# A change to a kernel

A Trainium2 kernel in Tile for eight cores. Each change is traced through the code before it is run; then its result is given, and at the end why.

## The reference

~~~python
import math
import jax, jax.numpy as jnp
from jax import lax
import numpy as np
D_MODEL = 2048
BATCH = 1
SEQ = 256
DEPTH = 1
EPS = 1e-6
CHUNK = 128
A_GROUPS = 8
A_WIDTH = 1024
A_GROUP_DIM = A_WIDTH // A_GROUPS
B_WIDTH = 1024
SHORT_CONV = 3
ATTN_HEADS = 8
ATTN_HEAD_DIM = 128
C_WIDTH = ATTN_HEADS * ATTN_HEAD_DIM
IDX_HEADS = 16
IDX_HEAD_DIM = 64
TOPK_MAX = 256
Q_BLOCK = 128
NUM_BUCKETS = 32
MAX_DISTANCE = 128
NEG_INF = -1e30
SECTION_SIZES = (
    A_WIDTH, A_WIDTH, A_WIDTH,
    B_WIDTH, B_WIDTH, B_WIDTH, B_WIDTH,
    C_WIDTH, C_WIDTH, C_WIDTH, C_WIDTH,
    IDX_HEADS * IDX_HEAD_DIM, IDX_HEAD_DIM, IDX_HEADS,
    D_MODEL, D_MODEL, D_MODEL,
)
IN_COLS = 18512
kernel_name = "hybrid_gated_sgu_shortconv_dsa"
def rmsnorm(x, g):
    xf = x.astype(jnp.float32)
    y = xf * lax.rsqrt(jnp.mean(xf * xf, axis=-1, keepdims=True) + EPS)
    return (y * g.astype(jnp.float32)).astype(x.dtype)
def t5_bucket(dist):
    n = jnp.maximum(dist, 0)
    max_exact = NUM_BUCKETS // 2
    nf = jnp.maximum(n, 1).astype(jnp.float32)
    large = max_exact + (jnp.log(nf / max_exact) / math.log(MAX_DISTANCE / max_exact)
                         * (NUM_BUCKETS - max_exact)).astype(jnp.int32)
    large = jnp.minimum(large, NUM_BUCKETS - 1)
    return jnp.where(n < max_exact, n, large)
def split_columns(p):
    outs = []
    off = 0
    for size in SECTION_SIZES:
        outs.append(p[..., off:off + size])
        off += size
    return outs
def spatial_gating(u, v, ws, bias):
    b_, L, _ = v.shape
    n_chunks = L // CHUNK
    mask = jnp.tril(jnp.ones((CHUNK, CHUNK), dtype=bool))
    ws = jnp.where(mask[None], ws, jnp.zeros_like(ws))
    v5 = v.reshape(b_, n_chunks, CHUNK, A_GROUPS, A_GROUP_DIM)
    mixed = jnp.einsum('gts,bnsgc->bntgc', ws, v5) + bias.T[None, None, :, :, None]
    return u * mixed.reshape(b_, L, A_WIDTH)
def short_gated_conv(gate_b, gate_c, x_in, conv_w):
    cx = gate_c * x_in
    conv = lax.conv_general_dilated(
        cx, conv_w[:, None, :].astype(cx.dtype), window_strides=(1,),
        padding=[(SHORT_CONV - 1, 0)], dimension_numbers=('NWC', 'WIO', 'NWC'),
        feature_group_count=B_WIDTH)
    return gate_b * conv
def dsa_attention(q, k, v, iq, ik, iw, rel_bias, topk):
    b_, L, _ = q.shape
    nb = L // Q_BLOCK
    qb_all = q.reshape(b_, nb, Q_BLOCK, ATTN_HEADS, ATTN_HEAD_DIM).swapaxes(0, 1)
    iq_all = iq.reshape(b_, nb, Q_BLOCK, IDX_HEADS, IDX_HEAD_DIM).swapaxes(0, 1)
    iw_all = (iw * (IDX_HEADS ** -0.5 * IDX_HEAD_DIM ** -0.5)).reshape(
        b_, nb, Q_BLOCK, IDX_HEADS).swapaxes(0, 1)
    k4 = k.reshape(b_, L, ATTN_HEADS, ATTN_HEAD_DIM)
    v4 = v.reshape(b_, L, ATTN_HEADS, ATTN_HEAD_DIM)
    key_pos = jnp.arange(L, dtype=jnp.int32)
    starts = jnp.arange(nb, dtype=jnp.int32) * Q_BLOCK
    scale = ATTN_HEAD_DIM ** -0.5
    gather = jax.vmap(lambda tb, ib: tb[ib])
    def block(args):
        qb, iqb, iwb, start = args
        qpos = start + jnp.arange(Q_BLOCK, dtype=jnp.int32)
        rel = jax.nn.relu(jnp.einsum('bqhd,bsd->bqsh', iqb, ik))
        score = jnp.einsum('bqsh,bqh->bqs', rel, iwb).astype(jnp.float32)
        causal = key_pos[None, None, :] <= qpos[None, :, None]
        score = jnp.where(causal, score, NEG_INF)
        _, idx = lax.top_k(score, topk)
        k_sel = gather(k4, idx)
        v_sel = gather(v4, idx)
        dist = qpos[None, :, None] - idx
        bias = rel_bias[t5_bucket(dist)].astype(jnp.float32)
        logits = jnp.einsum('bqhd,bqkhd->bqhk', qb, k_sel).astype(jnp.float32) * scale
        logits = logits + jnp.transpose(bias, (0, 1, 3, 2))
        logits = jnp.where((dist >= 0)[:, :, None, :], logits, NEG_INF)
        p = jax.nn.softmax(logits, axis=-1)
        return jnp.einsum('bqhk,bqkhd->bqhd', p.astype(v_sel.dtype), v_sel)
    out = lax.map(block, (qb_all, iq_all, iw_all, starts))
    return out.swapaxes(0, 1).reshape(b_, L, C_WIDTH)
def setup_float32(seed: int = 0) -> dict:
    key = jax.random.key(0)
    ks = jax.random.split(key, 14)
    f32 = jnp.float32
    nrm = lambda k, shape, s: jax.random.normal(k, shape, f32) * s
    return {
        "x": nrm(ks[0], (BATCH, SEQ, D_MODEL), 1.0),
        "norm_g": 1.0 + nrm(ks[1], (DEPTH, D_MODEL), 0.02),
        "w_in": nrm(ks[2], (DEPTH, D_MODEL, IN_COLS), D_MODEL ** -0.5),
        "a_ws": nrm(ks[3], (DEPTH, A_GROUPS, CHUNK, CHUNK), CHUNK ** -0.5),
        "a_b": 1.0 + nrm(ks[4], (DEPTH, A_GROUPS, CHUNK), 0.1),
        "b_conv": nrm(ks[5], (DEPTH, SHORT_CONV, B_WIDTH), SHORT_CONV ** -0.5),
        "p_a": nrm(ks[6], (DEPTH, A_WIDTH, D_MODEL), A_WIDTH ** -0.5),
        "p_b": nrm(ks[7], (DEPTH, B_WIDTH, D_MODEL), B_WIDTH ** -0.5),
        "p_c": nrm(ks[8], (DEPTH, C_WIDTH, D_MODEL), C_WIDTH ** -0.5),
        "w_o": nrm(ks[9], (DEPTH, D_MODEL, D_MODEL), D_MODEL ** -0.5),
        "rel_bias": nrm(ks[10], (NUM_BUCKETS, ATTN_HEADS), 0.5),
        "final_g": 1.0 + nrm(ks[11], (D_MODEL,), 0.02),
    }
def reference_float32(x, norm_g, w_in, a_ws, a_b, b_conv, p_a, p_b, p_c, w_o, rel_bias, final_g):
    L = x.shape[1]
    topk = min(TOPK_MAX, L // 4)
    for l in range(DEPTH):
        h = rmsnorm(x, norm_g[l])
        proj = jnp.einsum('bsd,de->bse', h, w_in[l])
        (a_u, a_v, a_z, b_bg, b_cg, b_x, b_z, c_q, c_k, c_v, c_z,
         i_q, i_k, i_w, g_a, g_b, g_c) = split_columns(proj)
        y_a = spatial_gating(a_u, a_v, a_ws[l], a_b[l]) * jax.nn.silu(a_z)
        y_b = short_gated_conv(b_bg, b_cg, b_x, b_conv[l]) * jax.nn.silu(b_z)
        y_c = dsa_attention(c_q, c_k, c_v, i_q, i_k, i_w, rel_bias, topk) * jax.nn.silu(c_z)
        m = (jax.nn.sigmoid(g_a) * (y_a @ p_a[l])
             + jax.nn.sigmoid(g_b) * (y_b @ p_b[l])
             + jax.nn.sigmoid(g_c) * (y_c @ p_c[l]))
        x = x + m @ w_o[l]
    return rmsnorm(x, final_g)
_drawn_inputs = setup_float32
def setup_float32(seed=0):
    import zlib
    import numpy as np
    out = dict(_drawn_inputs(seed))
    spreads = {}
    factors = {'norm_g': 3.01, 'final_g': 8.444, 'a_b': 5.079, 'rel_bias': 4.338}
    for name, (base, spread) in spreads.items():
        noise = np.random.default_rng([zlib.crc32(name.encode()), seed]).standard_normal(out[name].shape)
        drawn = base * np.exp(spread * noise) if base else spread * noise
        out[name] = __import__('jax').numpy.asarray(drawn.astype(out[name].dtype))
    for name, factor in factors.items():
        out[name] = (out[name] * factor).astype(out[name].dtype)
    return out
def setup_inputs():
    return {k: jnp.asarray(v).astype(jnp.bfloat16) for k, v in setup_float32(0).items()}
def reference(**inputs):
    out = reference_float32(**{k: v.astype(jnp.float32) for k, v in inputs.items()})
    return jax.tree.map(lambda v: v.astype(jnp.bfloat16), out)
~~~

## The kernel

This version passes the check below.

~~~python
import math
import ml_dtypes
import numpy as np
from concourse import bass, mybir
from concourse.libnrt import PhysicalAddress, get_dma_mask_from_physical, logical_to_physical_core_id
ALL = ("core_a", "core_b", "hbm")
BF = mybir.dt.bfloat16
F32 = mybir.dt.float32
ACT = mybir.ActivationFunctionType
ALU = mybir.AluOpType
AX = mybir.AxisListType
NEG = -1e30
GONE = -3e38
EVEN = (11264, 8192, 1024, 0, 2048, 6144)
ODD = (7168, 10240, 9216, 5120, 4096, 3072)
AHEAD = 10
EARLY = 20
LATE = 42
GATES = (12368, 14416, 16464)
def input_shard_spec():
    return {
        "a_ws": (None, ALL, None, None),
        "a_b": (None, ALL, None),
        "b_conv": (None, None, ALL),
        "p_a": (None, None, ALL),
        "p_b": (None, None, ALL),
        "p_c": (None, None, ALL),
        "w_o": (None, None, ALL),
        "rel_bias": (None, ALL),
        "final_g": (ALL,),
    }
def bf(a):
    return np.ascontiguousarray(np.asarray(a, dtype=np.float32).astype(ml_dtypes.bfloat16))
def bias_runs():
    n = 255 - np.arange(256)
    nf = np.maximum(n, 1).astype(np.float32)
    large = 16 + (np.log(nf / np.float32(16)) / np.float32(math.log(8.0)) * np.float32(16)).astype(np.int32)
    bucket = np.where(n < 16, n, np.minimum(large, 31))
    edges = [0] + [i for i in range(1, 256) if bucket[i] != bucket[i - 1]] + [256]
    return [(lo, hi, int(bucket[lo])) for lo, hi in zip(edges, edges[1:]) if bucket[lo] >= 16]
def consts():
    causal = np.where(np.arange(256)[None, :] <= np.arange(256)[:, None], 0.0, NEG)
    return bf(causal)
def send_pair(tc, cc, recv, src, dst):
    for arm in tc.SwitchCoreId([mybir.EngineType.Pool], n=128):
        base = arm.logical - arm.logical % 8
        me = arm.logical % 8
        phys = tuple(logical_to_physical_core_id(base + r, arm.node_id_4, trn_type="TRN2") for r in range(8))
        par = me & 1
        pa = PhysicalAddress.from_phys(phys[me ^ 1])
        m = get_dma_mask_from_physical(arm.pa.phys, phys[me ^ 1])
        cc.remote_dma_fused([bass.RemoteDMATransfer(dma_engine_mask=m, srcs=[src[:, 1 - par]], dsts=[bass.Dst(dst[:, par], rid=pa.rid, pnc=pa.pnc, write_sem=recv.sem)])])
    cc.wait_inc(recv, 16, acquire=[dst[:]])
class Stream:
    def __init__(self, nc, early, pool, sources, late):
        self.late = late
        self.early = early
        self.nc, self.pool, self.sources, self.tiles = nc, pool, sources, []
    def load(self, last):
        while len(self.tiles) <= min(last, len(self.sources) - 1):
            if len(self.tiles) < LATE:
                pool, name = (self.early, "e") if len(self.tiles) < EARLY else (self.pool, "w")
                t = pool.tile([128, 4, 256], BF, name=name)
            else:
                t = self.late.tile([128, 8, 256], BF, name=f"late{len(self.tiles) - LATE}")
            self.nc.sync.dma_start(out=t[:], in_=self.sources[len(self.tiles)])
            self.tiles.append(t)
    def get(self, i):
        self.load(i + (AHEAD if i >= EARLY else AHEAD - 4))
        return self.tiles[i]
def send_first(tc, cc, messages):
    for arm in tc.SwitchCoreId([mybir.EngineType.Pool], n=128):
        base = arm.logical - arm.logical % 8
        me = arm.logical % 8
        first = logical_to_physical_core_id(base, arm.node_id_4, trn_type="TRN2")
        pa = PhysicalAddress.from_phys(first)
        m = get_dma_mask_from_physical(arm.pa.phys, first)
        for recv, src, dst in messages:
            cc.remote_dma_fused([bass.RemoteDMATransfer(dma_engine_mask=m, srcs=[src], dsts=[bass.Dst(dst[:, me, 0:src.shape[1]], rid=pa.rid, pnc=pa.pnc, write_sem=recv.sem)])])
        if me == 0:
            for recv, src, dst in messages:
                cc.wait_inc(recv, 96, acquire=[dst[:]])
def kernel(tc, ins, outs):
    nc = tc.nc
    x, out = ins["x"][0], outs[0][0]
    w_in = ins["w_in"][0].rearrange("(k p) c -> p k c", p=128)
    causal_np = consts()
    causal_d = nc.inline_tensor(causal_np, name="causal_d")
    scratch = nc.dram_tensor("bias_rows", [23, 512], BF)
    with tc.sbuf_pool(name="sb", bufs=1) as sb, tc.sbuf_pool(name="we", bufs=7) as we, tc.sbuf_pool(name="wp", bufs=11) as wp, tc.sbuf_pool(name="lp", bufs=1) as lp, \
            tc.psum_pool(name="acc", bufs=3) as acc, tc.psum_pool(name="trp", bufs=2) as trp, tc.psum_pool(name="att", bufs=3) as att:
        def T(shape, dt, name):
            return sb.tile(shape, dt, name=name)
        rik = T([64, 8, 32], BF, "rik")
        rq = T([128, 8, 2, 32], BF, "rq")
        r1 = T([128, 2, 3, 256], BF, "r1")
        r2 = T([128, 2, 2, 256], BF, "r2")
        r3 = T([128, 2, 1, 256], BF, "r3")
        rk = T([80, 8, 32], F32, "rk")
        rmask = T([32, 8, 256], BF, "rmask")
        yall = [T([128, 8, 256], BF, f"yall{i}") for i in range(3)]
        mall = [T([128, 8, 128], BF, f"mall{i}") for i in range(4)]
        fin = [T([128, 8, 132], F32, f"fin{i}") for i in range(2)]
        fsq = T([128, 8, 3], F32, "fsq")
        g1 = T([128, 2, 3, 256], BF, "g1")
        g2 = T([128, 2, 2, 256], BF, "g2")
        g3 = T([128, 2, 1, 256], BF, "g3")
        wi_own = T([128, 2, 80], BF, "wi_own")
        xn = T([128, 4, 2, 512], BF, "xn")
        def load_x(eng, b):
            eng.dma_start(out=xn[:, b], in_=x[:, 512 * b:512 * b + 512].rearrange("(h p) c -> p h c", p=128))
        ident_t = T([128, 128], BF, "ident")
        ident = ident_t[:]
        rows = T([16, 128], BF, "rows")
        tapb = T([128, 3], BF, "tapb")
        load_x(nc.sync, 0)
        load_x(nc.scalar, 1)
        nc.scalar.dma_start(out=rows[:], in_=ins["norm_g"][0].rearrange("(k p) -> k p", p=128))
        nc.gpsimd.memset(ident, 0.0)
        nc.gpsimd.affine_select(out=ident, in_=ident, pattern=[[-1, 128]], compare_op=ALU.not_equal, fill=1.0, base=0, channel_multiplier=1)
        sel = T([128, 4, 128], BF, "sel")
        nc.gpsimd.memset(sel[:], 0.0)
        nc.gpsimd.affine_select(out=sel[:].rearrange("p g (a j) -> p g a j", a=4), in_=sel[:].rearrange("p g (a j) -> p g a j", a=4), pattern=[[-1, 4], [-4, 4], [0, 32]], compare_op=ALU.not_equal, fill=1.0, base=-64, channel_multiplier=1)
        zeros = T([128, 512], BF, "zeros")
        nc.vector.memset(zeros[:], 0.0)
        frow = T([23, 512], BF, "frow")
        nc.vector.memset(frow[:, 256:512], NEG)
        warm = T([128, 8], F32, "warm")
        nc.vector.memset(warm[:], 0.0)
        nc.scalar.activation(out=warm[:, 0:1], in_=warm[:, 1:2], func=ACT.Tanh)
        pid = nc.sync.partition_id()
        par = pid % 2
        def pair_cols(j):
            return EVEN[j] + 128 * pid + par * (ODD[j] - EVEN[j] - 128)
        pieces = []
        for col in [pair_cols(j) for j in range(6)] + [g + 256 * pid for g in GATES]:
            pieces += [w_in[:, 4 * b:4 * b + 4, bass.ds(col, 256)] for b in range(4)]
        pieces[0:8] = [pieces[4 * n + b] for b in range(4) for n in range(2)]
        for name in ("p_a", "p_c", "p_b"):
            v = ins[name][0].rearrange("(r p) c -> p r c", p=128)
            pieces += [v[:, 4 * b:4 * b + 4, :] for b in range(2)]
        v = ins["w_o"][0].rearrange("(r p) c -> p r c", p=128)
        pieces += [v[:, 8 * b:8 * b + 8, :] for b in range(2)]
        st_ = Stream(nc, we, wp, pieces, lp)
        st_.load(1)
        load_x(nc.sync, 2)
        st_.load(3)
        load_x(nc.sync, 3)
        st_.load(4)
        rb = T([23, 32], BF, "rb")
        nc.sync.dma_start(out=rb[:], in_=ins["rel_bias"].rearrange("b o -> o b").to_broadcast([23, 32]))
        st_.load(5)
        nc.sync.dma_start(out=wi_own[:], in_=w_in[:, bass.ds(2 * pid, 2), 12288:12368])
        st_.load(6)
        fold = T([128, 128], BF, "fold")
        nc.vector.memset(fold[:], 0.0)
        eye32 = fold[:, 0:32]
        with nc.allow_low_precision(reason="each sum has one term that is not zero"):
            nc.vector.tensor_reduce(out=eye32, in_=ident.rearrange("p (g j) -> p j g", g=4), axis=AX.X, op=ALU.add)
        for i in range(2):
            nc.vector.memset(fin[i][:], 0.0)
        nc.vector.memset(fin[0][:, 0, 130:131], 1e-6)
        nc.vector.memset(fsq[:], 0.0)
        nc.vector.memset(fsq[:, 0, 2:3], 1e-6)
        causal = T([32, 256], BF, "causal")
        ws = T([128, 128], BF, "ws")
        ab = T([128, 128], BF, "ab")
        with tc.manual_schedule(), tc.collective(replica_groups=[list(range(8))], shared_outs=[t[:] for t in (rik, rq, r1, r2, r3, rk, rmask, *yall, *mall, *fin, fsq)], sems=15) as cc:
            s = cc.sems
            def gather(dst, src, sem):
                cc.remote_dma_broadcast_einops(dst, src, remote_sem=sem, repeat="R p f -> S p R f")
                cc.wait_inc(sem, 16, acquire=[dst])
            ppid = nc.gpsimd.partition_id()
            idle = att.tile([128, 512], F32, name="at")
            for i in range(5):
                nc.tensor.matmul(idle[:], lhsT=zeros[:, 0:128], rhs=zeros[:], start=True, stop=True)
            ones = T([128, 128], mybir.dt.float32r, "ones")
            nc.gpsimd.memset(ones[:].bitcast(F32), 1.0)
            mhalf = T([128, 2], F32, "mhalf")
            nc.gpsimd.memset(mhalf[:], -0.5)
            iwT = T([128, 32], BF, "iwT")
            dg = T([128, 4, 32], F32, "dg")
            iq = T([128, 2, 2, 4, 32], BF, "iq")
            for t in (iwT, iq):
                nc.gpsimd.memset(t[:], 0.0)
            xT = T([128, 16, 256], BF, "xT")
            ss = T([128, 2, 4], F32, "ss")
            junk = T([128, 512], BF, "junk")
            junk2 = T([128, 512], BF, "junk2")
            ps0, ps1 = [acc.tile([128, 2, 256], F32, name="ps") for _ in range(2)]
            def transposes(b):
                pool, name = ((trp, "tp"), (att, "at"))[b % 2]
                tiles = [pool.tile([128, 4, 256], BF, name=name) for _ in range(2)]
                for kk in range(4):
                    for h in range(2):
                        nc.tensor.transpose(tiles[kk % 2][:, kk // 2, 128 * h:128 * h + 128], xn[:, b, h, 128 * kk:128 * kk + 128], ident)
                return tiles
            def scaled(b, tiles):
                for kk in range(4):
                    k = 4 * b + kk
                    if kk % 2:
                        nc.scalar.activation(out=xT[:, k, :], in_=tiles[1][:, kk // 2, :], func=ACT.Copy, scale=gcol[:, k:k + 1])
                    else:
                        nc.vector.tensor_scalar(out=xT[:, k, :], in0=tiles[0][:, kk // 2, :], scalar1=gcol[:, k:k + 1], scalar2=None, op0=ALU.mult)
            def squares(b):
                nc.scalar.activation(out=junk[:], in_=xn[:, b, 0, :], func=ACT.Square, accum_out=ss[:, 0, b:b + 1])
                nc.vector.scalar_tensor_tensor(out=junk2[:], in0=xn[:, b, 1, :], scalar=1.0, in1=xn[:, b, 1, :], op0=ALU.mult, op1=ALU.mult, accum_out=ss[:, 1, b:b + 1])
            def part(ps, base, b, lo=0, hi=4):
                w = st_.get(base + b)
                for kk in range(lo, hi):
                    k = 4 * b + kk
                    for h in range(2):
                        nc.tensor.matmul(ps[:, h, :], lhsT=w[:, kk, 128 * h:128 * h + 128], rhs=xT[:, k, :], start=k == 0 and h == 0, stop=k == 15 and h == 1)
            t0 = transposes(0)
            gp = att.tile([128, 4, 256], BF, name="at")
            nc.tensor.transpose(gp[:, 0, 0:16], rows[0:16, :], ident[0:16, 0:16])
            gcol = T([128, 16], F32, "gcol")
            nc.vector.tensor_copy(out=gcol[:], in_=gp[:, 0, 0:16])
            scaled(0, t0)
            scaled(1, transposes(1))
            squares(0)
            squares(1)
            def both(b):
                part(ps0, b, b)
                part(ps1, b + 1, b)
            both(0)
            scaled(2, transposes(2))
            squares(2)
            both(1)
            squares(3)
            scaled(3, transposes(3))
            both(2)
            part(ps0, 3, 3, 0, 2)
            s2 = T([128, 2], F32, "s2")
            nc.vector.tensor_reduce(out=s2[:], in_=ss[:], axis=AX.X, op=ALU.add)
            nc.vector.tensor_scalar(out=s2[:], in0=s2[:], scalar1=1.0 / 2048, scalar2=1e-6, op0=ALU.mult, op1=ALU.add)
            rstd = T([128, 2], F32, "rstd")
            nc.gpsimd.tensor_tensor(out=rstd[:], in0=s2[:], in1=mhalf[:], op=ALU.pow)
            xk = T([128, 2, 256], BF, "xk")
            nc.gpsimd.tensor_copy(out=xk[:], in_=xT[:, bass.ds(ppid * 2, 2), :])
            xown = T([128, 2, 256], BF, "xown")
            nc.gpsimd.tensor_copy(out=xown[:], in_=xn[:, bass.ds(ppid // 2, 1), :, bass.ds((ppid % 2) * 256, 256)].rearrange("p o h c -> p (o h) c"))
            nc.sync.dma_start(out=causal[:], in_=causal_d[bass.ds(pid * 32, 32), :])
            nc.sync.dma_start(out=ws[:], in_=ins["a_ws"][0, 0])
            diag = T([128, 2, 128], mybir.dt.float32r, "diag")
            rp = att.tile([128, 512], F32, name="at")
            for h in range(2):
                nc.vector.tensor_scalar(out=diag[:, h, :], in0=ident, scalar1=rstd[:, h:h + 1], scalar2=None, op0=ALU.mult)
            nc.tensor.matmul(rp[:, 0:256], lhsT=ones[:], rhs=diag[:].rearrange("p h q -> p (h q)"), start=True, stop=True)
            rbc = T([128, 256], F32, "rbc")
            nc.scalar.activation(out=rbc[:], in_=rp[:, 0:256], func=ACT.Copy)
            rbc2 = rbc[:].unsqueeze(1).to_broadcast([128, 2, 256])
            def evac(dst, ps):
                nc.vector.tensor_tensor(out=dst, in0=ps, in1=rbc2, op=ALU.mult)
            nc.sync.dma_start(out=tapb[:], in_=ins["b_conv"][0].rearrange("t c -> c t"))
            kp = att.tile([128, 512], F32, name="at")
            for k in range(2):
                nc.tensor.matmul(kp[0:80, 0:256], lhsT=wi_own[:, k, :], rhs=xk[:, k, :], start=k == 0, stop=k == 1)
            kpart = T([80, 256], F32, "kpart")
            nc.scalar.activation(out=kpart[:], in_=kp[0:80, 0:256], func=ACT.Copy)
            cc.remote_dma_broadcast_einops(rk[:], kpart[:], remote_sem=s[13], rearrange="R p (S q) -> S p R q")
            cc.wait_inc(s[13], 16, acquire=[rk[:]])
            part(ps0, 3, 3, 2, 4)
            evac(g1[:, :, 0, :], ps0[:])
            cc.remote_dma_broadcast_einops(rq[:], g1[:, :, 0, :], remote_sem=s[1], rearrange="R p h (S q) -> S p R h q")
            cc.wait_inc(s[1], 16, acquire=[rq[:]])
            for lo, hi, bucket in bias_runs():
                nc.gpsimd.tensor_copy(out=frow[:, lo:hi], in_=rb[:, bucket:bucket + 1].to_broadcast([23, hi - lo]))
            nc.gpsimd.tensor_copy(out=frow[:, 240:256], in_=rb[:, 15::-1])
            part(ps1, 4, 3)
            evac(g1[:, :, 1, :], ps1[:])
            def section(base):
                ps = acc.tile([128, 2, 256], F32, name="ps")
                for b in range(4):
                    part(ps, base, b)
                return ps
            ps2 = acc.tile([128, 2, 256], F32, name="ps")
            def part2(b):
                w = st_.get(8 + b)
                for kk in range(4):
                    k = 4 * b + kk
                    for t in range(2):
                        nc.tensor.matmul(ps2[:, t, :], lhsT=xT[:, k, 128 * t:128 * t + 128], rhs=w[:, kk, :], start=k == 0 and t == 0, stop=k == 15 and t == 1)
            part2(0)
            part2(1)
            iko = T([64, 32], BF, "iko")
            with nc.allow_low_precision(reason="the sums of eight float32 terms are rounded once"):
                nc.vector.tensor_reduce(out=iko[:], in_=rk[0:64].rearrange("p r q -> p q r"), axis=AX.X, op=ALU.add)
                nc.vector.tensor_reduce(out=iwT[64:80, :], in_=rk[64:80].rearrange("p r q -> p q r"), axis=AX.X, op=ALU.add)
            gather(rik[:], iko[:], s[0])
            wsm = T([128, 128], BF, "wsm")
            nc.gpsimd.affine_select(out=wsm[:], in_=ws[:], pattern=[[-1, 128]], compare_op=ALU.is_ge, fill=0.0, base=0, channel_multiplier=1)
            part2(2)
            nc.sync.dma_start(out=scratch[:, :], in_=frow[:])
            wps = att.tile([128, 4, 128], F32, name="at")
            for g in range(4):
                nc.tensor.matmul(wps[:, 0, 32 * g:32 * g + 32], lhsT=sel[:, g, :], rhs=iwT[:], start=g == 0, stop=g == 3)
            nc.vector.tensor_tensor(out=dg[:], in0=wps[:, 0, :].rearrange("p (g q) -> p g q", g=4), in1=eye32.unsqueeze(1).to_broadcast([128, 4, 32]), op=ALU.mult)
            hw = T([128, 4], F32, "hw")
            nc.vector.tensor_reduce(out=hw[:], in_=dg[:], axis=AX.X, op=ALU.add)
            part2(3)
            for t in range(2):
                nc.scalar.activation(out=g1[:, :, 2, 128 * t:128 * t + 128], in_=ps2[:, t, :].rearrange("p (h c) -> p h c", h=2), func=ACT.Copy, scale=rstd[:, t:t + 1])
            send_pair(tc, cc, s[2], g1, r1)
            nc.gpsimd.tensor_copy(out=r1[:, bass.ds(ppid % 2, 1)], in_=g1[:, bass.ds(ppid % 2, 1)])
            bias = T([128, 256], BF, "bias")
            masked = T([128, 384], BF, "masked")
            ikT = T([128, 256], BF, "ikT")
            for t in range(2):
                nc.vector.tensor_tensor(out=ikT[64 * t:64 * t + 64, :], in0=rik[:].rearrange("p r f -> p (r f)"), in1=rbc[0:64, :], op=ALU.mult)
            for t in range(2):
                half = slice(64 * t, 64 * t + 64)
                nc.vector.tensor_copy(out=iq[half, t], in_=rq[half, 0:8:2].rearrange("p r h q -> p h r q"))
            relu = T([128, 4, 256], BF, "relu")
            ps3 = acc.tile([128, 2, 256], F32, name="ps")
            part(ps3, 12, 0)
            for t in range(2):
                rs = att.tile([128, 512], F32, name="at")
                for h in range(2):
                    nc.tensor.matmul(rs[:, 256 * h:256 * h + 256], lhsT=iq[:, t, h].rearrange("p r q -> p (r q)"), rhs=ikT[:], start=True, stop=True)
                nc.scalar.activation(out=relu[:, t::2, :], in_=rs[:].rearrange("p (a b) -> p a b", a=2), func=ACT.Relu)
            heads = [T([128, 256], F32, f"heads{g}") for g in range(3)] + [T([128, 256], BF, "heads3")]
            for n, g in enumerate((0, 2, 1, 3)):
                if n == 0:
                    nc.vector.tensor_scalar(out=heads[0][:], in0=relu[:, g, :], scalar1=hw[:, g:g + 1], scalar2=None, op0=ALU.mult)
                else:
                    nc.vector.scalar_tensor_tensor(out=heads[n][:], in0=relu[:, g, :], scalar=hw[:, g:g + 1], in1=heads[n - 1][:], op0=ALU.mult, op1=ALU.add)
            part(ps3, 12, 1)
            tp = trp.tile([128, 4, 256], BF, name="tp")
            nc.tensor.transpose(tp[:, 0, 0:128], wsm[:], ident)
            taps = T([128, 3], F32, "taps")
            nc.gpsimd.tensor_copy(out=taps[:], in_=tapb[:])
            wsT = T([128, 128], BF, "wsT")
            nc.scalar.activation(out=wsT[:], in_=tp[:, 0, 0:128], func=ACT.Copy)
            nc.scalar.dma_start(out=ab[:], in_=ins["a_b"][0].to_broadcast([128, 128]))
            part(ps3, 12, 2)
            part(ps3, 12, 3, 0, 1)
            qT, kT, cz, cv, av = r1[:, 1, 0, :], r1[:, 0, 1, :], r1[:, 1, 1, :], r1[:, 1, 2, :], r1[:, 0, 2, :]
            sps = att.tile([128, 512], F32, name="at")
            nc.tensor.matmul(sps[:, 0:128], lhsT=qT[:, 0:128], rhs=kT[:, 0:128], start=True, stop=True)
            nc.tensor.matmul(sps[:, 128:384], lhsT=qT[:, 128:256], rhs=kT, start=True, stop=True)
            mp = att.tile([128, 512], F32, name="at")
            for n in range(2):
                nc.tensor.matmul(mp[:, 128 * n:128 * n + 128], lhsT=av[:, 128 * n:128 * n + 128], rhs=wsT[:], start=True, stop=True)
            sp = att.tile([128, 512], F32, name="at")
            nc.tensor.matmul(sp[:, 0:256], lhsT=fold[:], rhs=heads[3][:], start=True, stop=True)
            score = T([32, 256], F32, "score")
            nc.vector.tensor_tensor(out=score[:], in0=sp[0:32, 0:256], in1=causal[:], op=ALU.add)
            part(ps3, 12, 3, 1, 4)
            nc.sync.dma_start(out=bias[:], in_=bass.AP(scratch, 127, [[504, 16], [511, 8], [1, 256]]))
            top = T([32, 8], F32, "top")
            for i in range(8):
                nc.vector.max(out=top[:], in_=score[:])
                nc.vector.match_replace(out=score[:], in_to_replace=top[:], in_values=score[:], imm_value=GONE)
                if i == 4:
                    evac(g2[:, :, 0, :], ps3[:])
            mask = T([32, 256], BF, "mask")
            nc.vector.tensor_scalar(out=mask[:], in0=score[:], scalar1=-2e38, scalar2=NEG, op0=ALU.is_gt, op1=ALU.mult)
            gather(rmask[:], mask[:], s[4])
            def silu2(z, name):
                t = T([128, 256], BF, "t" + name)
                nc.scalar.activation(out=t[:], in_=z, func=ACT.Tanh, scale=0.5)
                o = T([128, 256], BF, "s" + name)
                nc.vector.scalar_tensor_tensor(out=o[:], in0=t[:], scalar=1.0, in1=z, op0=ALU.add, op1=ALU.mult)
                return o
            sz = silu2(cz, "c")
            mix = T([128, 2, 128], F32, "mix")
            nc.vector.tensor_tensor(out=mix[:], in0=mp[:, 0:256].rearrange("p (n t) -> p n t", n=2), in1=ab[:].unsqueeze(1).to_broadcast([128, 2, 128]), op=ALU.add)
            ps4 = section(16)
            evac(g2[:, :, 1, :], ps4[:])
            send_pair(tc, cc, s[3], g2, r2)
            nc.gpsimd.tensor_copy(out=r2[:, bass.ds(ppid % 2, 1)], in_=g2[:, bass.ds(ppid % 2, 1)])
            au, az, bx, bcg = r2[:, 0, 0, :], r2[:, 0, 1, :], r2[:, 1, 0, :], r2[:, 1, 1, :]
            bz, bbg = r3[:, 0, 0, :], r3[:, 1, 0, :]
            cx = T([128, 258], F32, "cx")
            nc.gpsimd.memset(cx[:, 0:2], 0.0)
            nc.gpsimd.tensor_tensor(out=cx[:, 2:258], in0=bcg, in1=bx, op=ALU.mult)
            ps5 = section(20)
            for a in range(4):
                own = slice(32 * a, 32 * a + 32)
                nc.vector.tensor_tensor(out=masked[own, 0:128], in0=bias[own, 128:256], in1=rmask[:, a, 0:128], op=ALU.add)
                nc.vector.tensor_tensor(out=masked[own, 128:384], in0=bias[own, :], in1=rmask[:, a + 4, :], op=ALU.add)
            lg = T([128, 384], F32, "lg")
            nmx = T([128, 2], F32, "nmx")
            sm = T([128, 2], F32, "sm")
            pr = T([128, 384], BF, "pr")
            pn = T([128, 384], BF, "pn")
            HALVES = ((0, 128), (128, 256))
            for h, (lo, n) in enumerate(HALVES):
                nc.vector.scalar_tensor_tensor(out=lg[:, lo:lo + n], in0=sps[:, lo:lo + n], scalar=128 ** -0.5, in1=masked[:, lo:lo + n], op0=ALU.mult, op1=ALU.add)
                nc.vector.tensor_reduce(out=nmx[:, h:h + 1], in_=lg[:, lo:lo + n], axis=AX.X, op=ALU.max, negate=True)
                nc.scalar.activation(out=pr[:, lo:lo + n], in_=lg[:, lo:lo + n], func=ACT.Exp, bias=nmx[:, h:h + 1], accum_out=sm[:, h:h + 1])
            evac(g3[:, :, 0, :], ps5[:])
            send_pair(tc, cc, s[6], g3, r3)
            nc.gpsimd.tensor_copy(out=r3[:, bass.ds(ppid % 2, 1)], in_=g3[:, bass.ds(ppid % 2, 1)])
            nc.vector.reciprocal(out=sm[:], in_=sm[:])
            sa = silu2(az, "a")
            for h, (lo, n) in enumerate(HALVES):
                nc.scalar.activation(out=pn[:, lo:lo + n], in_=pr[:, lo:lo + n], func=ACT.Copy, scale=sm[:, h:h + 1])
            nc.vector.tensor_tensor(out=sa[:], in0=sa[:], in1=au, op=ALU.mult)
            ya = T([128, 256], BF, "ya")
            nc.vector.tensor_tensor(out=ya[:], in0=mix[:].rearrange("p n t -> p (n t)"), in1=sa[:], op=ALU.mult)
            cc.remote_dma_broadcast_einops(yall[0][:], ya[:], remote_sem=s[5], repeat="R p f -> S p R f")
            cv1 = T([128, 256], F32, "cv1")
            nc.scalar.activation(out=cv1[:], in_=cx[:, 0:256], func=ACT.Copy, scale=taps[:, 0:1])
            tg = [None] * 3
            def gate(i, ps):
                if i < 2:
                    gf = lp.tile([128, 8, 256], BF, name=f"late{i}")[:, 0:4].bitcast(F32).rearrange("p (a b) c -> p a (b c)", a=2)
                else:
                    gf = T([128, 2, 256], F32, f"gf{i}")[:]
                evac(gf, ps[:])
                tg[i] = T([128, 2, 256], BF, f"tg{i}")
                nc.scalar.activation(out=tg[i][:], in_=gf, func=ACT.Tanh, scale=0.5)
            psg = section(24)
            psh = acc.tile([128, 2, 256], F32, name="ps")
            part(psh, 28, 0)
            part(psh, 28, 1)
            part(psh, 28, 2, 0, 2)
            tp = trp.tile([128, 4, 256], BF, name="tp")
            tpf = tp[:].rearrange("p a b -> p (a b)")
            for i in range(3):
                nc.tensor.transpose(tpf[:, 128 * i:128 * i + 128], pn[:, 128 * i:128 * i + 128], ident)
            part(psh, 28, 2, 2, 4)
            part(psh, 28, 3, 0, 1)
            pT = T([128, 384], BF, "pT")
            nc.vector.tensor_copy(out=pT[:], in_=tpf[:, 0:384])
            op = att.tile([128, 512], F32, name="at")
            nc.tensor.matmul(op[:, 0:128], lhsT=cv[:, 0:128], rhs=pT[:, 0:128], start=True, stop=True)
            nc.tensor.matmul(op[:, 128:256], lhsT=cv[:, 0:128], rhs=pT[:, 128:256], start=True, stop=False)
            nc.tensor.matmul(op[:, 128:256], lhsT=cv[:, 128:256], rhs=pT[:, 256:384], start=False, stop=True)
            def tap(i):
                nc.vector.scalar_tensor_tensor(out=cv1[:], in0=cx[:, i:i + 256], scalar=taps[:, i:i + 1], in1=cv1[:], op0=ALU.mult, op1=ALU.add)
            tap(1)
            tap(2)
            yc = T([128, 256], BF, "yc")
            nc.vector.tensor_tensor(out=yc[:], in0=op[:, 0:256], in1=sz[:], op=ALU.mult)
            cc.remote_dma_broadcast_einops(yall[2][:], yc[:], remote_sem=s[5], repeat="R p f -> S p R f")
            cc.wait_inc(s[5], 32, acquire=[yall[0][:], yall[2][:]])
            sb_ = silu2(bz, "b")
            nc.vector.tensor_tensor(out=sb_[:], in0=sb_[:], in1=bbg, op=ALU.mult)
            yb = T([128, 256], BF, "yb")
            nc.vector.tensor_tensor(out=yb[:], in0=cv1[:], in1=sb_[:], op=ALU.mult)
            gather(yall[1][:], yb[:], s[12])
            gate(0, psg)
            part(psh, 28, 3, 1, 4)
            gate(1, psh)
            gate(2, section(32))
            nc.scalar.activation(out=warm[:, 2:3], in_=tg[2][:, 0, 0:1], func=ACT.Sqrt, scale=0.0)
            x4 = T([128, 256], BF, "x4")
            nc.gpsimd.tensor_scalar(out=x4[:], in0=xown[:, 1, :], scalar1=4.0, scalar2=None, op0=ALU.mult)
            fg = T([128, 256], BF, "fg")
            nc.scalar.dma_start(out=fg[:], in_=ins["final_g"][:].unsqueeze(0).to_broadcast([128, 256]))
            for h in range(2):
                tok = slice(128 * h, 128 * h + 128)
                for t in range(2):
                    terms = []
                    for n, i in enumerate((0, 2, 1)):
                        ps = acc.tile([128, 2, 256], F32, name="ps") if n == 0 else att.tile([128, 2, 256], F32, name="at")
                        for r in range(8):
                            w = st_.get(36 + 2 * n + r // 4)
                            nc.tensor.matmul(ps[:, 0, 0:128], lhsT=w[:, r % 4, 128 * t:128 * t + 128], rhs=yall[i][:, r, tok], start=r == 0, stop=r == 7)
                        term = T([128, 128], F32, f"term{h}{t}{i}")
                        nc.vector.scalar_tensor_tensor(out=term[:], in0=tg[i][:, t, tok], scalar=1.0, in1=ps[:, 0, 0:128], op0=ALU.add, op1=ALU.mult)
                        terms.append(term)
                        if n == 1:
                            nc.vector.tensor_tensor(out=terms[0][:], in0=terms[0][:], in1=terms[1][:], op=ALU.add)
                    mT = T([128, 128], BF, f"mT{h}{t}")
                    nc.vector.tensor_tensor(out=mT[:], in0=terms[0][:], in1=terms[2][:], op=ALU.add)
                    recv = s[8 + t] if h else s[7]
                    cc.remote_dma_broadcast_einops(mall[2 * h + t][:], mT[:], remote_sem=recv, repeat="R p f -> S p R f")
                    if h:
                        cc.wait_inc(recv, 16, acquire=[mall[2 + t][:]])
                    elif t:
                        cc.wait_inc(recv, 32, acquire=[mall[0][:], mall[1][:]])
            for h in range(2):
                msg = T([128, 132], F32, f"msg{h}")
                body = msg[:, 0:128].bitcast(BF)
                sums = T([128, 2], F32, "sums") if h else msg[:, 128:130]
                edge = 160
                for i, c in enumerate((slice(0, edge), slice(edge, 256))):
                    po = acc.tile([128, 2, 256], F32, name="ps")
                    pc = po[:, 0, c]
                    last = h == 1 and i == 1
                    if last:
                        nc.tensor.matmul(pc, lhsT=ident, rhs=x4[:, c], start=True, stop=False)
                    for t in range(2):
                        for r in range(8):
                            w = st_.get(LATE + r // 4).rearrange("p (r t) c -> p r t c", t=2)
                            nc.tensor.matmul(pc, lhsT=mall[2 * h + t][:, r, :], rhs=w[:, r % 4, t, c], start=not last and t == 0 and r == 0, stop=t == 1 and r == 7)
                    squared = T([128, c.stop - c.start], BF, f"squared{h}{i}")
                    if last:
                        nc.scalar.activation(out=squared[:], in_=pc, func=ACT.Square, scale=0.25 * 2048 ** -0.5, accum_out=sums[:, i:i + 1])
                        nc.vector.scalar_tensor_tensor(out=body[:, c], in0=pc, scalar=0.25, in1=fg[:, c], op0=ALU.mult, op1=ALU.mult)
                    else:
                        res = T([128, c.stop - c.start], F32, f"res{h}{i}")
                        nc.vector.scalar_tensor_tensor(out=res[:], in0=pc, scalar=0.25, in1=xown[:, h, c], op0=ALU.mult, op1=ALU.add)
                        nc.scalar.activation(out=squared[:], in_=res[:], func=ACT.Square, scale=2048 ** -0.5, accum_out=sums[:, i:i + 1])
                        nc.vector.tensor_tensor(out=body[:, c], in0=res[:], in1=fg[:, c], op=ALU.mult)
                send_first(tc, cc, [(s[10], msg[:, 0:130], fin[0])] if h == 0 else [(s[11], sums[:], fsq), (s[14], msg[:, 0:128], fin[1])])
            for h in range(2):
                st = T([128, 1], F32, f"st{h}")
                nc.vector.tensor_reduce(out=st[:], in_=fsq[:] if h else fin[0][:, :, 128:131], axis=AX.XY, op=ALU.add)
                nc.vector.reciprocal(out=st[:], in_=st[:])
                nc.scalar.activation(out=st[:], in_=st[:], func=ACT.Sqrt)
                o = T([128, 8, 256], BF, f"o{h}")
                for lo, hi in ((0, 2), (2, 4), (4, 8)):
                    nc.vector.tensor_scalar(out=o[:, lo:hi], in0=fin[h][:, lo:hi, 0:128].bitcast(BF), scalar1=st[:], scalar2=None, op0=ALU.mult)
                    nc.sync.dma_start(out=out[128 * h:128 * h + 128, 256 * lo:256 * hi], in_=o[:, lo:hi, :].rearrange("p r f -> p (r f)"))
~~~

## The check

Each version is built for the chip and then run in the instruction-level simulator with its race detector on. The run must end, and the outputs must be finite and agree with the reference within bounds. A version can fail by a data race, a semaphore race, a deadlock, NaN or inf, wrong values, a read of memory that it has not written, or a refusal by the build. The simulator fills memory that was never written with NaN and refuses most reads of bytes that still belong to an earlier tile. Tile gives a tile its slot at its first write; tiles of one tag take their slots in the order in which the code first writes them, while other ready work may be reordered; a deadlock over slots is found when the kernel is built. The race detector takes semaphore waits and drains, with what follows from them, as order. Queue order serves between TensorE's matmuls and transposes, except in the row-tile case below; on another engine it does not order a compute instruction's write after an earlier compute instruction's read, whatever the distance. It also counts as data races, when nothing orders them, two engines on one PSUM bank and 32-partition quadrant, reads included; two matmuls from different row tiles of one tiling mode into one bank and quadrant; and two Pool instructions in which different Q7 cores both read or both write the same 16 partitions, the cores being counted from each operand's start partition. A wait on an engine's compute instruction covers its earlier compute instructions. Most reads of SBUF or PSUM bytes last written under another tensor's name are refused, padding included.

## Change 1, to the kernel above

~~~diff
--- before.py
+++ after.py
@@ -118,9 +118,6 @@
         nc.scalar.dma_start(out=rows[:], in_=ins["norm_g"][0].rearrange("(k p) -> k p", p=128))
         nc.gpsimd.memset(ident, 0.0)
         nc.gpsimd.affine_select(out=ident, in_=ident, pattern=[[-1, 128]], compare_op=ALU.not_equal, fill=1.0, base=0, channel_multiplier=1)
-        sel = T([128, 4, 128], BF, "sel")
-        nc.gpsimd.memset(sel[:], 0.0)
-        nc.gpsimd.affine_select(out=sel[:].rearrange("p g (a j) -> p g a j", a=4), in_=sel[:].rearrange("p g (a j) -> p g a j", a=4), pattern=[[-1, 4], [-4, 4], [0, 32]], compare_op=ALU.not_equal, fill=1.0, base=-64, channel_multiplier=1)
         zeros = T([128, 512], BF, "zeros")
         nc.vector.memset(zeros[:], 0.0)
         frow = T([23, 512], BF, "frow")
@@ -154,9 +151,8 @@
         st_.load(6)
         fold = T([128, 128], BF, "fold")
         nc.vector.memset(fold[:], 0.0)
-        eye32 = fold[:, 0:32]
         with nc.allow_low_precision(reason="each sum has one term that is not zero"):
-            nc.vector.tensor_reduce(out=eye32, in_=ident.rearrange("p (g j) -> p j g", g=4), axis=AX.X, op=ALU.add)
+            nc.vector.tensor_reduce(out=fold[:, 0:32], in_=ident.rearrange("p (g j) -> p j g", g=4), axis=AX.X, op=ALU.add)
         for i in range(2):
             nc.vector.memset(fin[i][:], 0.0)
         nc.vector.memset(fin[0][:, 0, 130:131], 1e-6)
@@ -178,8 +174,7 @@
             nc.gpsimd.memset(ones[:].bitcast(F32), 1.0)
             mhalf = T([128, 2], F32, "mhalf")
             nc.gpsimd.memset(mhalf[:], -0.5)
-            iwT = T([128, 32], BF, "iwT")
-            dg = T([128, 4, 32], F32, "dg")
+            iwT = T([96, 32], F32, "iwT")
             iq = T([128, 2, 2, 4, 32], BF, "iq")
             for t in (iwT, iq):
                 nc.gpsimd.memset(t[:], 0.0)
@@ -292,12 +287,11 @@
             nc.gpsimd.affine_select(out=wsm[:], in_=ws[:], pattern=[[-1, 128]], compare_op=ALU.is_ge, fill=0.0, base=0, channel_multiplier=1)
             part2(2)
             nc.sync.dma_start(out=scratch[:, :], in_=frow[:])
-            wps = att.tile([128, 4, 128], F32, name="at")
-            for g in range(4):
-                nc.tensor.matmul(wps[:, 0, 32 * g:32 * g + 32], lhsT=sel[:, g, :], rhs=iwT[:], start=g == 0, stop=g == 3)
-            nc.vector.tensor_tensor(out=dg[:], in0=wps[:, 0, :].rearrange("p (g q) -> p g q", g=4), in1=eye32.unsqueeze(1).to_broadcast([128, 4, 32]), op=ALU.mult)
+            iwt = T([32, 32], F32, "iwt")
+            nc.vector.transpose(out=iwt[:], in_=iwT[64:96, :])
             hw = T([128, 4], F32, "hw")
-            nc.vector.tensor_reduce(out=hw[:], in_=dg[:], axis=AX.X, op=ALU.add)
+            for a in range(4):
+                nc.vector.tensor_copy(out=hw[32 * a:32 * a + 32, :], in_=iwt[:, a:16:4])
             part2(3)
             for t in range(2):
                 nc.scalar.activation(out=g1[:, :, 2, 128 * t:128 * t + 128], in_=ps2[:, t, :].rearrange("p (h c) -> p h c", h=2), func=ACT.Copy, scale=rstd[:, t:t + 1])
~~~

### Trace

1. Hunks in order.
   - Hunk 1 drops `sel` [128, 4, 128] BF, its memset and its `affine_select` on Pool.
   - Hunk 2 drops the alias `eye32`; the reduce writes `fold[:, 0:32]` directly.
   - Hunk 3 turns `iwT` from [128, 32] BF into [96, 32] F32 and drops `dg`. The memset loop over `(iwT, iq)` stays.
   - Hunk 4 drops `wps` (one tile of tag `at` in PSUM pool `att`), four matmuls, the multiply into `dg` and the reduce into `hw`. It adds `iwt` [32, 32] F32, a VectorE transpose of `iwT[64:96, :]`, and four copies `hw[32 * a:32 * a + 32, :]` from `iwt[:, a:16:4]`. No semaphore or collective line changes.

2. Dropped names. Is `sel`, `eye32`, `dg` or `wps` read anywhere else? Apart from its own in-place `affine_select`, `sel` was read only as `lhsT=sel[:, g, :]`, `eye32` only in the `dg` multiply, `dg` only in the reduce into `hw`, and `wps` only in that multiply. All these readers go. `fold` is still read by `lhsT=fold[:]` in the `sp` matmul, and it is written in full: `memset(fold[:], 0.0)` for 128 columns, then the reduce for columns 0 to 31. Its value is the same as before.

3. `iwT` bytes. Does the transpose read anything unwritten? Pool zeroes all of [96, 32]. Then `tensor_reduce(out=iwT[64:80, :], in_=rk[64:80]...)` fills partitions 64 to 79 from `rk`, after `cc.wait_inc(s[13], 16, acquire=[rk[:]])`. Partitions 80 to 95 keep the Pool zeros. So 64 to 95 are all written under the name `iwT`. The reduce overlaps the memset across engines, and Tile tracks write-after-write on a tile, so the order comes from its generated waits. The F32 output of the reduce stays inside the `allow_low_precision` block, which is harmless.

4. The transpose. Input is 32 partitions starting at 64, 32 F32 columns; output is 32 partitions starting at 0. The Trainium skill's VectorE page gives this engine a transpose of 32×32 blocks from SBUF to SBUF, and this is exactly one block. There is one SBUF input, so the two-input quadrant hang does not arise. The skill does not say whether 4-byte elements are excluded, and no printed line shows a refusal. The result is `iwt[j, c] = iwT[64 + c, j]`, for c from 0 to 31; c = 0 to 15 are the sixteen indexer heads, because `wi_own` covers 80 columns: 64 of the key and 16 of the weights.

5. The copies. `iwt[:, a:16:4]` has 4 columns for each a: a = 0 gives 0, 4, 8, 12; a = 1 gives 1, 5, 9, 13; a = 3 gives 3, 7, 11, 15. The shape [32, 4] equals `hw[32a:32a+32, :]`. Output starts 0, 32, 64 and 96 are whole quadrants, and the four trips write all 512 elements of `hw`. The transpose-to-copy dependency on VectorE is through the tile `iwt`, which Tile tracks; so is `hw` to the score chain. The pipeline drain alone would not cover it, but generated semaphores do.

6. Pool `att`, 3 slots. Before, the order was `kp`, `wps`, two `rs`, `sps`, `mp`, `sp`, `op`. Now `wps` is missing. Could a slot cycle appear? `kp` is freed by the `kpart` copy, and each `rs` by its Relu. Then `sps`, `mp` and `sp` fill three slots; `sp` is freed by the `score` add and `mp` by `mix`, neither of which needs `op`. `op` therefore finds a slot. Space use falls, so no sum is needed. On TensorE, `part2(2)` now runs straight into `part2(3)`, both on `ps2`, as one accumulation.

7. Which head must `hw[32a + j, g]` hold? The old selector had `pattern=[[-1, 4], [-4, 4], [0, 32]]` over the axes g, a, j with `base=-64` and multiplier 1. It is 1 where p − 64 − g − 4a = 0, thus p = 64 + 4a + g. The matmul gave `wps[32a + j, g, q] = iwT[64 + 4a + g, q]`, and the diagonal multiply kept q = j. Old: `hw[32a + j, g]` = weight of head 4a + g.
   New: column g of `a:16:4` is a + 4g, so `hw[32a + j, g]` = weight of head a + 4g.

8. Are the heads perhaps ordered a + 4g on the relu side? The q columns come from `EVEN[0]` = 11264 plus 128·pid on even cores, 256 columns each, so core 2R carries heads 4R to 4R + 3. Half h of `g1` holds heads 4R + 2h (partitions 0 to 63) and 4R + 2h + 1 (64 to 127). `iq[half, t]` from `rq[half, 0:8:2]` lays out h, R, q; the matmul's output partition is 32R + q. `relu[:, t::2, :]` with a = h puts this at g = t + 2h. So `relu[32R + q, g]` is head 4R + 2h + t = 4R + g.

9. The product `relu[:, g, :] * hw[:, g:g + 1]` thus pairs head 4a + g with weight a + 4g. Trips: a = 0, g = 0 pairs 0 with 0 (right); a = 0, g = 1 pairs 1 with 4; a = 1, g = 0 pairs 4 with 1; a = 2, g = 3 pairs 11 with 14; a = 3, g = 3 pairs 15 with 15. Only heads 0, 5, 10 and 15 are right; twelve of sixteen carry another head's weight.

10. Does the error reach the output? `fold` sums the four groups into `score`, and eight rounds of `max`/`match_replace` select the top 64. The iw weights are independent random projections of both signs, so the scores are largely different. For queries below 64 every causal key is chosen and nothing changes. For the other 192 of 256 tokens another set of keys is masked, with logits made large by `norm_g` × 3.01. `yc` changes there, and through `p_c` and `w_o` so does the final row. All values stay finite: the mask is still 0 or −1e30 and 64 keys survive.

11. Weighing. Memory, order, slots and shapes close at steps 2 to 6; the one open point is F32 in the transpose, for which nothing printed gives a refusal. The head permutation of steps 7 to 9 is certain on every schedule. The forecast is that the version builds and runs to its end, and that its outputs are finite but disagree with the reference for most later tokens.

Verdict before the run: it gives wrong values (chance of passing: 4 in 100).

### Result

The version gave wrong values.

~~~text
AssertionError: relative error 7.816570e-02 > 2e-2
assert 0.07816570178146975 < 0.02
~~~

## Trying a fix

Steps 7 to 9 already found this fault: `iwt[:, a:16:4]` gives `hw[32a + j, g]` the weight of head a + 4g, while `relu` holds head 4a + g. Only four of sixteen heads are paired rightly, so other keys are masked, hence 7.816570e-02 against the bound 2e-2.

~~~diff
--- before.py
+++ after.py
@@ -292,5 +292,5 @@
             hw = T([128, 4], F32, "hw")
             for a in range(4):
-                nc.vector.tensor_copy(out=hw[32 * a:32 * a + 32, :], in_=iwt[:, a:16:4])
+                nc.vector.tensor_copy(out=hw[32 * a:32 * a + 32, :], in_=iwt[:, 4 * a:4 * a + 4])
             part2(3)
             for t in range(2):
~~~

With columns 4a to 4a + 3, `hw[32a + j, g]` holds the weight of head 4a + g for query j, as the dropped selector and diagonal gave. The slice still has four columns and lies within 0 to 15, so shapes, tiles, slots and waits stay as in the run that reached its end. The weights now stay in float32 instead of bfloat16, which can only move selections near a tie. A small risk is a second error that the large one hid. Chance of passing: 95 in 100.

The patched version passed the check.

The pass confirms the one-line repair in the build and simulator; the patched version was not run on a chip. The patch cures the fault: it changes which four columns each copy reads, and adds no wait or order. It gives up nothing of the change: the transpose, the four copies and the removals of `sel`, `dg` and `wps` stay. The code shows no other place with this slip.

## Why change 1 failed

The deciding rule is the code's own layout: a per-partition scalar must carry the head that its partition block and column have in `relu`, which is 4a + g. Before the change the pattern of `sel`, with steps of 1 for g and 4 for a, kept that order. A chip would be harmed as well, since the permutation is in the program's access patterns.

The trace in hindsight. The forecast was right. Steps 7 to 9 decided it, by deriving head 4a + g from both `sel` and `iq` and testing the pairs.

Step 6 is false in "the order was `kp`, `wps`, two `rs`" as the start of the pool's use: the tag `at` also serves `rp` before `kp`, and `idle`, `gp` and the tiles of odd b before that. After `op`, `at` serves eight more tiles, those of n = 1 and 2 in the loop that fills `mall`. Its listing is a middle stretch, and its conclusion stands. In step 10, "nothing changes" for queries below 64 holds, since at most 64 causal keys exist there.

The patched version keeps the F32 transpose, and its pass settles that open point of steps 4 and 11 for the build and simulator. It also leaves `wps` out, so step 6's slot question closes. The run showed no second fault.

To carry over. When a selector matmul is replaced by a transpose and strided copies, work out which index each old output element held from the selector's pattern and from its consumer's layout, and test the new slice on an off-diagonal pair such as a = 0, g = 1.
